# A change to a kernel

A Trainium2 kernel in raw Bass. Each change is traced through the code before it is run; then its result is given, and at the end why.

## The inputs

From the reference program:

~~~python
D_MODEL = 1024
BATCH = 1
SEQ = 512
DEPTH = 1
N_MEM = 256
ATTN_HEADS = 8
ATTN_HEAD_DIM = D_MODEL // 16
DILATED_PATTERNS = ((128, 1), (512, 4), (2048, 16))
RET_HEADS = 4
RET_QK_DIM = D_MODEL // 16
RET_V_DIM = D_MODEL // 8
RET_CHUNK = 128
RET_BASE_EXP = 5
ATTN_WIDTH = ATTN_HEADS * ATTN_HEAD_DIM
RET_QK_WIDTH = RET_HEADS * RET_QK_DIM
RET_V_WIDTH = RET_HEADS * RET_V_DIM
MIX_WIDTH = ATTN_WIDTH + RET_V_WIDTH
IN_PROJ_COLS = 3 * ATTN_WIDTH + 2 * RET_QK_WIDTH + 2 * RET_V_WIDTH
MEM_HEADS = 4
MEM_HEAD_DIM = D_MODEL // MEM_HEADS
N_GROUPS = 4
EXPERTS_PER_GROUP = 8
N_EXPERTS = N_GROUPS * EXPERTS_PER_GROUP
EXPERT_TOP_K = 2
EXPERT_FF = D_MODEL // 2
MOE_BLOCK = 128
NORM_EPS = 1e-6
GN_EPS = 1e-5
NEG_INF = -1e30
DEPTH_2 = 2
HEAD_DIM = 64
ROPE_DIM = HEAD_DIM // 4
ROPE_THETA = 500000.0
Q_BLOCK = 128
LN_EPS = 1e-5
DIFF_HEADS = 4
NSA_HEADS = 8
NSA_KV_HEADS = 2
NSA_CMP_LEN = 32
NSA_CMP_STRIDE = 16
NSA_CMP_HIDDEN = 256
NSA_SEL_LEN = 64
NSA_TOPK = 8
def setup_inputs(seed=0):
    out = dict(first_inputs(seed))
    for name, value in second_inputs(seed + 1).items():
        if name != "x":
            out[name + "_2"] = value
    return out
def setup_inputs(seed=0):
    import zlib
    import numpy as np
    out = dict(_drawn_inputs(seed))
    spreads = {}
    factors = {'attn_q_norm_w': 3.138,
     'attn_k_norm_w': 3.233,
     'norm_mem_w': 4.135,
     'mem_q_norm_w': 3.411,
     'mem_k_norm_w': 4.126,
     'diff_subln_2': 90.962,
     'nsa_pe_2': 42.257,
     'nsa_cmp_b1_2': 195.605,
     'nsa_cmp_w1_2': 3.467}
    for name, (base, spread) in spreads.items():
        noise = np.random.default_rng([zlib.crc32(name.encode()), seed]).standard_normal(out[name].shape)
        drawn = base * np.exp(spread * noise) if base else spread * noise
        out[name] = jnp.asarray(drawn.astype(out[name].dtype))
    for name, factor in factors.items():
        out[name] = (out[name] * factor).astype(out[name].dtype)
    return out
~~~

## The kernel

This version passes the check below. Parts that the changes do not touch are left out, as marked.

~~~python
import math
from contextlib import ExitStack
import numpy as np
import concourse.bass as bass
from concourse import mybir
F32 = mybir.dt.float32
FR = mybir.dt.float32r
I32 = mybir.dt.int32
U32 = mybir.dt.uint32
ALU = mybir.AluOpType
ACT = mybir.ActivationFunctionType
AX = mybir.AxisListType.X
# ... lines 13 to 36 left out
class Engine:
# ... lines 38 to 45 left out
    def wait_ge(self, sem, value):
        if self.passed.get(sem.name, 0) < value:
            self.e.wait_ge(sem, value)
            self.passed[sem.name] = value
# ... lines 50 to 53 left out
class Tally:
# ... lines 55 to 63 left out
    def tick(self, *key):
        self.n += self.step
        if Tally.counting:
            assert key not in self.value, (self.name, key)
            self.value[key] = self.n
        assert self.value[key] == self.n, (self.name, key)
        return self.sem, self.step
    def at(self, *key):
        return self.sem, self.value.get(key, 1) if Tally.counting else self.value[key]
# ... lines 73 to 77 left out
        self.banks = banks
# ... lines 79 to 82 left out
        self.turn = {}
# ... lines 84 to 91 left out
        self.turn[of] = n + 1
# ... lines 93 to 110 left out
        return tuple(self.banks.index(self.where[key]) for key in keys)
# ... lines 112 to 128 left out
    half = 8
# ... lines 130 to 153 left out
def weight_units(a):
# ... lines 155 to 163 left out
    def mlp(layer):
        up, down = a["mlp_w_up_2"][layer], a["mlp_w_down_2"][layer]
# ... lines 166 to 196 left out
        self.prior, used = [], {}
# ... lines 198 to 202 left out
        self.landed = [Tally(nc, f"{name}_landed{r}", 16) for r in range(RAW)]
# ... lines 204 to 215 left out
    def __init__(self, key, n, q, keys, values, tab, bank, rows, at, spot, full=False,
                 table=None, more=None):
# ... lines 218 to 223 left out
        self.bank = bank
        self.rows = rows
        self.at = at
# ... lines 227 to 233 left out
        self.T = Engine(nc, nc.tensor, "pe")
# ... lines 235 to 237 left out
        self.Y = Engine(nc, nc.sync, "sp")
# ... lines 239 to 273 left out
        rows = [also(f"tmp{i}", [P, D]) for i in range(2)]
# ... lines 275 to 278 left out
        self.banks = Banks([ctx.enter_context(nc.psum_tensor(f"PB{i}", [P, 512], F32)) for i in range(8)])
# ... lines 280 to 285 left out
        self.x1 = Blocks(nc, "e", slots, NPAIR, [0, 2, 3, 5, 6, 4])
# ... lines 287 to 313 left out
        def on(name, step=1):
# ... lines 315 to 349 left out
def sp_send(k, upto):
    w = k.w
    while w.sent < upto:
# ... lines 353 to 356 left out
        k.Y.e.dma_start(w.rows(u).rearrange("p (k n) -> p k n", k=kt), src).then_inc(*w.landed[u % RAW].tick(u))
# ... lines 358 to 360 left out
def act_cut(k, u, part=None):
    w = k.w
    at = half_of(part, w.units[u][0] * w.units[u][1])
    k.A.wait_ge(*w.landed[u % RAW].at(u))
    if w.prior[u] is not None:
        k.A.wait_ge(*w.freed[w.prior[u]])
    k.A.e.activation(w.splits[w.split_of[u]][0][:, at], w.rows(u)[:, at], ACT.Copy).then_inc(
        *(w.half_hi if part == 0 else w.hi).tick(u))
def dve_cut(k, u, part=None):
    w = k.w
    at = half_of(part, w.units[u][0] * w.units[u][1])
    wh, wl = w.splits[w.split_of[u]]
    k.V.wait_ge(*(w.half_hi if part == 0 else w.hi).at(u))
    k.V.e.tensor_tensor(wl[:, at], w.rows(u)[:, at], wh[:, at].bitcast(F32), ALU.subtract).then_inc(
        *(w.half_lo if part == 0 else w.lo).tick(u))
def products(te, bank, terms, start, stop):
    for n, (l, r) in enumerate(terms):
        ins = te.matmul(bank, l, r, start=(start and n == 0), stop=(stop and n == len(terms) - 1), skip_group_check=True)
# ... lines 379 to 383 left out
        ins = te.matmul(bank, l, r, start=(n == 0), stop=(n == len(pairs) - 1))
# ... lines 385 to 388 left out
        ins = k.T.e.transpose(bank[0:s.shape[1], 128 * n:128 * n + m], s, k.ident[0:m, 0:m])
    return ins
def stay_awake(k, n):
    bank = k.banks.next(k.T)
    for _ in range(n):
        k.T.e.transpose(bank[:, 0:128], k.ident[:], k.ident[:])
def first_of(e):
    return e[0].key[1] if isinstance(e[0], Tile) else e
def blocks_of(rows, n=8):
    return [rows[:, 128 * c:128 * c + 128] for c in range(n)]
UPWARDS = [(0, 0), (0, 1), (0, 2), (1, 0), (0, 3), (1, 1), (1, 2), (1, 3)]
DOWNWARDS = [(0, 3), (0, 2), (0, 1), (1, 1), (0, 0), (1, 0), (1, 2), (1, 3)]
# ... lines 401 to 403 left out
    T, done, (FH, FL) = k.T, k.projected, feats or (k.FH, k.FL)
# ... lines 405 to 407 left out
    for n, (half, i) in enumerate(steps):
# ... lines 409 to 415 left out
        at = slice(128 * i, 128 * i + 128)
# ... lines 417 to 419 left out
        ins = products(T.e, k.banks[name, p, i][:, 0:m], terms, half == 0, half == 1)
# ... lines 421 to 442 left out
def pe_features(k, site, i, rows, of=Banks.ALL):
    for half in range(2):
        bank = k.banks.take(k.T, (site, i, half), k.feat_lo.at(site, i, half), of=of)
# ... lines 446 to 448 left out
    for half in range(2):
# ... lines 450 to 455 left out
    for half in range(2):
# ... lines 457 to 463 left out
    k.A.e.activation(rows, src, ACT.Square, accum_out=k.rstat[site, i]).then_inc(*k.squared.tick(site, i))
# ... lines 465 to 476 left out
def act_heads(k, site, n, bank, ready, scale=1.0):
# ... lines 478 to 512 left out
    bank = k.banks.take(k.T, ("turn",) + key, k.piece.at(*key), of=Banks.FLIPS)
# ... lines 514 to 522 left out
    banks = [k.banks.take(k.T, ("scores",) + t.key, k.peaked.at(*t.key)) for t in pair]
    for t, bank in zip(pair, banks):
        ins = k.T.e.matmul(bank[:, 0:t.n], t.q, t.keys, start=True, stop=(t.more is None))
        if t.more is None:
            ins.then_inc(*k.scored.tick(*t.key))
    for t, bank in zip(pair, banks):
# ... lines 529 to 554 left out
    bank = k.banks.take(k.T, ("weights",) + t.key, copied(k, t))
# ... lines 556 to 579 left out
    ins = ve.reciprocal(rec, d)
# ... lines 581 to 583 left out
        ins = ve.tensor_tensor(r3, r3, k.gates[:, key[1], 12 * key[2]:12 * key[2] + 12].rearrange(
            "p (h b) -> p b h", b=3)[:, 1:3, :], ALU.mult)
    elif key[0] == "dn1":
        V.settle(ins)
        ins = ve.tensor_scalar(rec[:, 4:8], rec[:, 4:8], k.lam[:, 2:3], None, ALU.mult)
    ins.then_inc(*k.dve_step.tick("over", *key))
def pe_apply(k, pair):
    T, ops = k.T, []
# ... lines 592 to 602 left out
        t, (at, l, r, first, last) = pair[c], ops[c][n]
        ins = T.e.matmul(k.banks["sums", *t.bank[0]][t.rows, at], l, r, start=first, stop=last, skip_group_check=True)
# ... lines 605 to 609 left out
    T, t = k.T, pair[1]
    key = t.bank[0]
    bank = k.banks.take(T, ("over",) + key, k.act_step.at("over", *key))
    T.wait_ge(*k.dve_step.at("over", *key))
    for c, rows, col in columns(overs(k, t)):
        ins = T.e.matmul(bank[rows, 128 * c:128 * c + 128], col, k.ident[:], start=True, stop=True, skip_group_check=True)
# ... lines 616 to 646 left out
        for lag, what in ((0, "score"), (1, "weigh"), (2, "turn"), (3, "apply")):
            if 0 <= s - lag < len(seq):
                yield what, seq[s - lag]
        for lag, what in ((3, "finish"), (4, "even"), (5, "store"), (6, "rest")):
# ... lines 651 to 702 left out
def pe_mix(k):
    T, te = k.T, k.T.e
# ... lines 705 to 708 left out
        for half in range(2):
            bank = k.banks.take(T, ("mix", i, half), k.gained.at(i, half))
            flips(k, bank, blocks_of(k.X[:, i, :])[4 * half:4 * half + 4]).then_inc(*k.feat_turned.tick("mix", i, half))
    def turn(p):
        def after(i):
# ... lines 714 to 719 left out
        return after
    for p in range(6):
        pe_project(k, "w_in", p, 2 * p, NT, lambda i: featured(k, "mix", i), mix_until(k, p),
                   after=(turn(p - 1) if p else None))
# ... lines 724 to 726 left out
        for half in range(2):
# ... lines 728 to 757 left out
def dve_mix(k):
    V, ve = k.V, k.V.e
    V.wait_ge(*k.om_in[0].at("mix"))
    for i in range(NT):
        for half in range(2):
# ... lines 763 to 766 left out
        for half in range(2):
            V.wait_ge(*k.feat_hi.at("mix", i, half))
            sl = (slice(None), slice(4 * half, 4 * half + 4), slice(128 * i, 128 * i + 128))
            ve.tensor_tensor(k.FL[sl], mix_features(k, i, half), k.FH[sl].bitcast(F32),
                             ALU.subtract).then_inc(*k.feat_lo.tick("mix", i, half))
        if i in (0, 2):
            dve_cut(k, i // 2)
# ... lines 774 to 778 left out
    for p in range(6):
        if p < 5:
            dve_cut(k, 2 * p + 2)
# ... lines 782 to 800 left out
        if p < 5:
            dve_cut(k, 2 * p + 3)
# ... lines 803 to 808 left out
def pool_mix(k):
    a, sm, ge = k.a, k.m_small, k.G.e
    k.G.wait_ge(*k.x_in[3].at())
    for n, (dst, src) in enumerate(((sm[:, 0:64], a["attn_q_norm_w"][0]), (sm[:, 64:128], a["attn_k_norm_w"][0]),
# ... lines 813 to 820 left out
    Y, a = k.Y, k.a
# ... lines 822 to 847 left out
def pe_ret_scores(k, g, part):
    T = k.T
    if (g, part) == (0, 0):
        T.wait_ge(*k.rk_out.at(3))
    for j in (2 * part, 2 * part + 1):
        banks = [k.banks.take(T, ("rs", h, j), k.ret_decayed.at(h, j)) for h in (2 * g, 2 * g + 1)]
        for b, bank in zip((0, 64), banks):
# ... lines 855 to 857 left out
    T = k.T
    bank = k.banks.take(T, ("ret", h), k.ret_normed.at(h), hold=True)
# ... lines 860 to 863 left out
        ins = group(T.e, bank[:, 128 * i:128 * i + 128],
                    [(ret_weights(k, h, j)[:, 128 * i:128 * i + 128], k.rv[:, j, 128 * h:128 * h + 128]) for j in range(4)])
# ... lines 866 to 873 left out
def dve_ret_decayed(k, g, part):
    V = k.V
    for j in (2 * part, 2 * part + 1):
# ... lines 877 to 887 left out
        ins = ve.bn_stats(st[:, 6 * i:6 * i + 6], ob[:, 128 * i:128 * i + 128])
    V.settle(ins)
    for i in range(4):
        ins = ve.bn_aggr(st[:, 24 + 2 * i:26 + 2 * i], st[:, 6 * i:6 * i + 6])
# ... lines 892 to 894 left out
def act_ret_normed(k, h):
    A, ob, st, rows = k.A, k.banks["ret", h], k.stat[:, 16:64], k.ret_rows
# ... lines 897 to 899 left out
    for i in range(4):
        at = slice(128 * i, 128 * i + 128)
        ins = A.e.activation(rows[:, at], ob[:, at], ACT.Identity, bias=st[:, 40 + i:41 + i], scale=st[:, 36 + i:37 + i])
# ... lines 903 to 917 left out
def pe_dilated(k):
    T, u0 = k.T, k.start["w_out"]
# ... lines 920 to 922 left out
    def turn_mem(i):
        if i < 2:
            pe_features(k, "mem", i, k.tmp[i], of=Banks.FLIPS)
    first = out(0, steps=UPWARDS, early=3, after=turn_mem)
    T.wait_ge(*k.piece.at("mix", 1, 3))
    T.wait_ge(*k.panel_v.at("mix", 2, 3))
    for what, e in walk(k.seq1):
        stay_awake(k, {("apply", 8): 8, ("apply", 24): 14, ("turn", 28): 10, ("apply", 28): 6}.get((what, first_of(e)), 0))
        if not isinstance(e[0], Tile):
            kind, i = e
            if kind == "two" and what == "score":
                pe_ret_scores(k, *i)
            elif kind == "ret" and what == "turn":
                pe_ret_sums(k, i)
            elif kind == "ret" and what == "store":
                k.banks.release(("ret", i))
            elif kind == "out" and what == "score":
                next(first)
# ... lines 941 to 944 left out
        elif what == "apply":
# ... lines 946 to 949 left out
        elif what == "score":
# ... lines 951 to 955 left out
    finish(first)
    finish(out(1))
def act_dilated(k):
    A = k.A
    A.wait_ge(*k.projected.at("w_in", 5, 3))
    for what, e in walk(k.seq1):
        if not isinstance(e[0], Tile):
            kind, i = e
            if kind == "dec" and what == "apply":
# ... lines 965 to 968 left out
            elif kind == "mem" and what == "score":
# ... lines 970 to 974 left out
            elif kind == "cut" and what == "apply":
# ... lines 976 to 984 left out
        elif what == "score":
# ... lines 986 to 1014 left out
def dve_dilated(k):
    V = k.V
    V.wait_ge(*k.projected.at("w_in", 5, 3))
    for what, e in walk(k.seq1):
        if not isinstance(e[0], Tile):
            kind, i = e
            if kind == "dec" and what == "apply":
                dve_dec(k, i)
            elif kind == "two" and what == "score":
                dve_ret_decayed(k, *i)
            elif kind == "ret" and what == "apply":
# ... lines 1026 to 1028 left out
            elif kind == "mem" and what == "score":
                dve_mean(k, "mem", i)
            elif kind == "mem" and what == "apply":
# ... lines 1032 to 1035 left out
            elif kind == "cut" and what == "even":
                dve_cut(k, k.start["w_out"] + i)
        elif what == "turn":
            dve_weights(k, e)
        elif what == "score":
# ... lines 1041 to 1049 left out
def dve_add(k, name, half, i, scale):
    V, ve = k.V, k.V.e
    xs, bank = k.X[:, i, 512 * half:512 * half + 512], k.banks[name, half, i]
    V.wait_ge(*k.projected.at(name, half, i))
    if scale is None:
        ins = ve.tensor_tensor(xs, xs, bank[:], ALU.add)
    else:
        ins = ve.scalar_tensor_tensor(out=xs, in0=xs, scalar=scale, in1=bank[:], op0=ALU.mult, op1=ALU.add)
    ins.then_inc(*k.res.tick(name, half, i))
    V.wait_ge(*k.res.at(name, half, i))
def dve_out(k):
# ... lines 1061 to 1063 left out
    dve_cut(k, u0 + 2)
# ... lines 1065 to 1067 left out
    dve_cut(k, u0 + 3)
    dve_cut(k, u0 + 4)
    dve_cut(k, u0 + 6)
    for i in range(NT):
        dve_add(k, "w_out", 1, i, None)
    dve_cut(k, u0 + 5)
def dve_out_ln(k, name, n):
    u0 = k.start[name]
    dve_cut(k, u0 + 2)
# ... lines 1077 to 1079 left out
    dve_cut(k, u0 + 3)
    for i in range(NT):
        dve_add(k, name, 1, i, ALPHA)
        dve_ln_center(k, n, i)
        if i == 2:
            dve_cut(k, u0 + 4, 0)
        if i in (1, 2):
            dve_features(k, ("ln", n), i - 1)
        if i == 2:
            dve_cut(k, u0 + 4, 1)
        dve_ln_scale(k, n, i)
        if i == 2:
            dve_cut(k, u0 + 5)
    dve_features(k, ("ln", n), 2)
    dve_features(k, ("ln", n), 3)
def pool_dilated(k):
# ... lines 1096 to 1107 left out
    for n, (dst, src) in enumerate(((k.mem_norms[:, 0:256], a["mem_q_norm_w"][0]),
# ... lines 1109 to 1112 left out
def sp_dilated(k):
    Y, a = k.Y, k.a
    Y.e.dma_start(k.om[1][:], a["norm_memkv_w"][0].partition_broadcast(P)).then_inc(*k.om_in[1].tick("memkv"))
    for n, (i, h) in enumerate(MIX_ORDER):
# ... lines 1117 to 1129 left out
def mem_tiles(k):
    seq = []
    k.groups["mem"] = [("mem", i, half) for i in range(NT) for half in range(2)]
    for i in range(NT):
        for h in range(4):
# ... lines 1135 to 1138 left out
            at = [slice(256 * (h % 2) + 128 * half, 256 * (h % 2) + 128 * half + 128) for half in range(2)]
            q = [k.e_qT[:, 2 * h + c, 128 * i:128 * i + 128] for c in range(2)]
            key = ("mem", i, h // 2)
            seq.append(Tile(("mem", n), 256, q[0], k.e_kT[:, 2 * h, :], values, k.zero, (key, evened(k, *key)),
                            slice(0, P), at, spot(k, n // 2, h % 2), full=(h % 2 == 1), more=(q[1], k.e_kT[:, 2 * h + 1, :])))
# ... lines 1144 to 1149 left out
def pe_memory(k):
    T = k.T
# ... lines 1152 to 1155 left out
    def turn(site, p, n):
        def after(i):
# ... lines 1158 to 1175 left out
    first = mem_out(k, 0, steps=[(0, 0), (1, 0), (0, 1), (0, 2), (1, 1), (0, 3), (1, 2), (1, 3)], early=3)
    for what, e in walk(k.seq2):
# ... lines 1178 to 1230 left out
    for what, e in walk(k.seq2):
# ... lines 1232 to 1278 left out
    for what, e in walk(k.seq2):
# ... lines 1280 to 1303 left out
    Y, a = k.Y, k.a
# ... lines 1305 to 1319 left out
    k.acts, k.aT, k.sig = [nsp[c][:] for c in (0, 1)], [nsp[c][:] for c in (2, 3)], [k.ptr[c][:] for c in (0, 1)]
# ... lines 1321 to 1344 left out
def pe_router(k):
    T, te, u0 = k.T, k.T.e, k.start["w_mo"]
# ... lines 1347 to 1349 left out
        for half in range(2):
# ... lines 1351 to 1363 left out
    finish(mem_out(k, 1, after=behind, steps=BY_TILE))
# ... lines 1365 to 1368 left out
    stay_awake(k, 24)
    bank = k.banks.take(T, ("count",), k.dve_step.at("places", "marked"))
    T.wait_ge(*k.dve_step.at("router", "chosen"))
    ones, strict = k.tri[:, 511:639], k.tri[:, 383:511]
    te.matmul(bank[:, 0:128], strict, k.ms, start=True, stop=True, skip_group_check=True)
    for c in (3, 2, 1):
        ins = te.matmul(bank[:, 128 - 32 * c:128], ones, k.ms[:, 0:c, :], start=False, stop=True, skip_group_check=True)
    ins.then_inc(*k.pe_step.tick("count"))
    bank = k.banks.take(T, ("total",), k.dve_step.at("router", "count"))
    ins = group(te, bank[:, 0:32], [(ones, k.ms[:, i, :]) for i in range(NT)])
    ins.then_inc(*k.pe_step.tick("total"))
    pe_places(k, "places", 0, NPAIR, k.pe_step, k.dve_step)
def pe_places(k, what, w, n, pe_step, dve_step, marked=None):
    T = k.T
    bank = k.banks.take(T, (what,), dve_step.at(what, "rows"))
    T.wait_ge(*dve_step.at(marked or what, "marked"))
    for m in range(8):
        for side in range(2):
            ins = T.e.matmul(bank[64 * side:64 * side + 64, 0:n], k.slot1[:, m, :], k.token1[:, m, w, side:2 * n:2],
                             start=(m == 0), stop=(m == 7), skip_group_check=True)
# ... lines 1389 to 1405 left out
def dve_router(k):
    V, ve, u0 = k.V, k.V.e, k.start["w_mo"]
    dve_cut(k, u0 + 2)
    dve_cut(k, u0 + 3)
# ... lines 1410 to 1430 left out
        ins = ve.max(k.gm[:, i, :], k.g8[:, i, :])
    V.settle(ins)
    for i in range(NT):
        ins = ve.max_index(k.gi[:, i, :], k.gm[:, i, :], k.g8[:, i, :])
# ... lines 1435 to 1471 left out
    dve_clean(k, k.x1, 0)
# ... lines 1473 to 1508 left out
def sp_router(k):
    Y, a, x, mo = k.Y, k.a, k.x1, k.start["w_mo"]
    Y.wait_ge(*k.w.freed[mo - 1])
    sp_load(k, x, 0)
    Y.wait_ge(*k.w.lo.at(mo + 1))
    sp_load(k, x, 1)
# ... lines 1515 to 1519 left out
    for n, (dst, src) in enumerate(((k.tri, a["c_tri"]), (k.iota, a["c_iota"]), (k.tokv, a["c_tok"]),
                                    (k.gainT, a["l_moe"]), (k.cap, a["c_cap"]))):
        Y.e.dma_start(dst, src).then_inc(*k.c3_in.tick(5 + n))
    sp_load(k, x, 2)
    sp_load(k, x, 3)
    Y.wait_ge(*k.w.lo.at(mo + 3))
    sp_load(k, x, 4)
    for i in range(NT):
        if i == 3:
            Y.wait_ge(*k.projected.at("w_mo", 1, 3))
            sp_load(k, x, 5)
            sp_load(k, x, 6)
        Y.wait_ge(*k.rowed.at("moe", i))
        Y.e.dma_start(k.hd[128 * i:128 * i + 128, :], k.xg[i % 3]).then_inc(*k.hd_out[i].tick())
    sp_load(k, x, 7)
    Y.wait_ge(*x.gathered[0].at(0))
    sp_load(k, x, 8)
class Blocks:
    def __init__(self, nc, name, slots, pairs, last):
# ... lines 1539 to 1541 left out
        self.loads = [(which, 0) for which in ("gate", "up")]
        for n in range(1, pairs + 1):
            self.loads += [("gate", n), ("up", n)] * (n < pairs) + [("down", n - 1)]
        self.loads = [(which, n, side) for which, n in self.loads for side in range(2)]
        order = [u % len(slots) for u in range(len(self.loads) - len(last))] + last
        self.slot_of = dict(zip(self.loads, order))
        self.prior = [max((w for w in range(u) if order[w] == order[u]), default=None) for u in range(len(order))]
        self.landed = [on(f"landed{c}", 16) for c in range(len(slots))]
        self.gathered = [on(f"gathered{c}", 16) for c in range(3)]
        self.fed_turned, self.multiplied, self.at_turned = on("fed_turned"), on("multiplied"), on("at_turned")
        self.fed_a, self.fed_v, self.gated = on("fed_a"), on("fed_v"), on("gated")
        self.acted, self.at_out, self.y_a, self.y_v = on("acted"), on("at_out"), on("y_a"), on("y_v")
        self.begun = on("begun")
        self.cleaned, self.marked, self.summed, self.added = on("cleaned"), on("marked"), on("summed"), on("added")
    def weights(self, which, n, side):
        rows = 4 if which == "down" else 8
        return self.slots[self.slot_of[which, n, side]].rearrange("p (k n) -> p k n", k=rows)
def sp_load(k, x, u, part=None):
    which, n, side = x.loads[u]
    if x.prior[u] is not None:
        k.Y.wait_ge(*(x.begun if part == 0 else x.multiplied).at(*x.loads[x.prior[u]]))
    name, rows = {"gate": ("w_exp_gate", 8), "up": ("w_exp_up", 8), "down": ("w_exp_down", 4)}[which]
    w, e = k.a[name][0], 2 * n + side
    if x is k.x1:
        src = w[e].rearrange("(p k) n -> p k n", k=rows)
    elif Tally.counting:
        src = w[0].rearrange("(p k) n -> p k n", k=rows)
    else:
        if e not in k.eid:
            k.eid[e] = k.nc.sync.value_load(k.over_i[0:1, e:e + 1], min_val=0, max_val=NEXP - 1)
        src = w[bass.ds(k.eid[e], 1)].rearrange("e (p k) n -> (e p) k n", k=rows)
    at = slice(0, rows) if part is None else slice(rows // 2 * part, rows // 2 * part + rows // 2)
    k.Y.e.dma_start(x.weights(which, n, side)[:, at, :], src[:, at, :]).then_inc(
        *x.landed[x.slot_of[x.loads[u]]].tick(*((u, "first") if part == 0 else (u,))))
def pe_blocks(k, x):
    T, m = k.T, x.pairs
    def turn(n):
        T.wait_ge(*x.cleaned.at(n))
        for half in range(2):
            bank = k.banks.take(T, ("fed", n, half), (x.fed_v if half else x.fed_a).at(n))
            flips(k, bank, [k.xg[n % 3][:, 4 * half + c::8] for c in range(4)]).then_inc(*x.fed_turned.tick(n, half))
    def product(n, which, lhs, rows, banks):
        for side in range(2):
            u = x.loads.index((which, n, side))
            T.wait_ge(*x.landed[x.slot_of[which, n, side]].at(u))
        ws = [x.weights(which, n, side) for side in range(2)]
        for half, bank in enumerate(banks):
            at = slice(512 * half, 512 * half + 512)
            for c in range(rows):
                for side in range(2):
                    ins = T.e.matmul(bank[64 * side:64 * side + 64, :], lhs[:, 128 * c + 64 * side:128 * c + 64 * side + 64],
                                     ws[side][:, c, at], start=(c == 0), stop=(c == rows - 1), skip_group_check=True)
                    if (half, c) == (len(banks) - 1, rows - 1):
                        ins.then_inc(*x.multiplied.tick(which, n, side))
                    elif x is k.x1 and n == 0 and which != "down" and c == rows // 2 - 1:
                        ins.then_inc(*x.begun.tick(which, n, side))
    def give_back(n):
        T.wait_ge(*x.marked.at(n))
        for i in range(NT):
            for half in range(2):
                T.wait_ge(*x.y_v.at(n, half))
                bank, at = k.banks.take(T, ("sum", n, i, half), x.added.at(n, i, half)), slice(512 * half, 512 * half + 512)
                to = k.stands[:, 128 * i:128 * i + 128]
                group(T.e, bank[:], [(to, k.y_hi[:, at]), (to, k.y_lo[:, at])]).then_inc(*x.summed.tick(n, i, half))
    def give_back_last():
        n = m - 1
        todo = [(i, half) for i in range(NT) for half in range(2)]
        def part(i, half, last):
            bank, at = k.banks["sum", n, i, half], slice(512 * half, 512 * half + 512)
# ... lines 1611 to 1613 left out
        def begin(i, half):
            T.wait_ge(*x.y_v.at(n - 1, half))
            k.banks.take(T, ("sum", n, i, half), x.added.at(n, i, half))
            part(i, half, False)
        def end(i, half):
            T.wait_ge(*x.y_v.at(n, half))
            part(i, half, True).then_inc(*x.summed.tick(n, i, half))
# ... lines 1621 to 1629 left out
    if x is k.x1:
        stay_awake(k, 56)
    turn(0)
    for n in range(m + 1):
        if n < m:
# ... lines 1635 to 1637 left out
            product(n, "gate", k.xT[n % 2], 8, [bank])
        if n == 0 and x is k.x1:
# ... lines 1640 to 1647 left out
            give_back(n - 2)
        if n < m:
            product(n, "up", k.xT[n % 2], 8, [k.banks.take(T, ("up", n), x.acted.at(n))])
        if n:
            banks = [k.banks.take(T, ("y", n - 1, half), x.y_v.at(n - 1, half)) for half in range(2)]
            T.wait_ge(*x.at_out.at(n - 1))
            product(n - 1, "down", k.aT[(n - 1) % 2], 4, banks)
    give_back_last()
def act_blocks(k, x):
    A, ae, m = k.A, k.A.e, x.pairs
    def feed(n):
        A.wait_ge(*x.fed_turned.at(n, 0))
        if n >= 2:
            A.wait_ge(*x.multiplied.at("up", n - 2, 1))
        ae.activation(k.xT[n % 2][:, 0:512], k.banks["fed", n, 0][:], ACT.Copy).then_inc(*x.fed_a.tick(n))
    def high(n):
        last = n == m - 1
        A.wait_ge(*x.multiplied.at("down", n, 1))
# ... lines 1666 to 1669 left out
        for half in range(2):
            at = slice(512 * half, 512 * half + 512)
            ae.activation((k.end_hi if last else k.y_hi)[:, at], k.banks["y", n, half][:], ACT.Copy).then_inc(
                *x.y_a.tick(n, half))
    if x is k.x1:
# ... lines 1675 to 1677 left out
    for n in range(m + 1):
        if n:
            A.wait_ge(*x.at_turned.at(n - 1))
            if n >= 3:
                A.wait_ge(*x.multiplied.at("down", n - 3, 1))
            ae.activation(k.aT[(n - 1) % 2], k.banks["at", n - 1][:], ACT.Copy).then_inc(*x.at_out.tick(n - 1))
        if n < m:
            A.wait_ge(*x.multiplied.at("gate", n, 1))
# ... lines 1686 to 1692 left out
        if x is k.x1 and n == m:
            act_cut(k, k.start["after"])
        if n not in (0, m - 1):
            high(n - 1)
    if x is k.x1:
        act_cut(k, k.start["after"] + 1)
def dve_blocks(k, x):
    V, ve, m = k.V, k.V.e, x.pairs
    def feed(n):
        V.wait_ge(*x.fed_turned.at(n, 1))
        if n >= 2:
            V.wait_ge(*x.multiplied.at("up", n - 2, 1))
# ... lines 1705 to 1722 left out
    def low(n):
        hi, lo = (k.end_hi, k.end_lo) if n == m - 1 else (k.y_hi, k.y_lo)
        for half in range(2):
            sl = slice(512 * half, 512 * half + 512)
# ... lines 1727 to 1730 left out
    if x is k.x1:
        dve_gates(k, "gates", NPAIR, k.pe_step, k.dve_step)
    for n in range(m + 1):
# ... lines 1734 to 1743 left out
        if x is k.x1 and n == m:
            dve_cut(k, k.start["after"])
        if n < m:
            V.wait_ge(*x.gated.at(n))
            V.wait_ge(*x.multiplied.at("up", n, 1))
            if n >= 2:
                V.wait_ge(*x.at_turned.at(n - 2))
            ve.scalar_tensor_tensor(out=k.acts[n % 2], in0=k.sig[n % 2], scalar=k.row_gate[:, n:n + 1], in1=k.banks["up", n][:],
                                    op0=ALU.mult, op1=ALU.mult).then_inc(*x.acted.tick(n))
        if n not in (0, m - 1):
            low(n - 1)
    add(m - 1)
    if x is k.x1:
        dve_cut(k, k.start["after"] + 1)
def pool_blocks(k, x):
    m = x.pairs
    def gather(n):
        if n >= 3:
            k.G.wait_ge(*x.fed_turned.at(n - 3, 1))
        k.G.e.indirect_dma_start(k.xg[n % 3], None, k.hd, bass.IndirectOffsetOnAxis(ap=k.rows_u[:, n:n + 1], axis=0),
# ... lines 1764 to 1766 left out
def pool_experts(k):
    k.G.wait_ge(*k.dve_step.at("places", "rows"))
    pool_blocks(k, k.x1)
def sp_experts(k):
    x, a0 = k.x1, k.start["after"]
    for u in (9, 11):
        for part in range(2):
            sp_load(k, x, u, part)
            sp_load(k, x, u + 1, part)
    for u in range(13, len(x.loads)):
        sp_load(k, x, u)
    for slot, upto in ((1, a0 + 2), (4, a0 + 4)):
        k.Y.wait_ge(*x.multiplied.at(*[load for load in x.loads if x.slot_of[load] == slot][-1]))
        sp_send(k, upto)
def all_done(k, x, e):
    n = x.pairs - 1
    for t in (x.at_out.at(n), x.y_a.at(n, 1), x.summed.at(n, 3, 1), x.added.at(n, 3, 1)):
        e.wait_ge(*t)
def dve_more(k):
# ... lines 1786 to 1812 left out
    for w, v in enumerate((k.tokv, k.gate.rearrange("p c i -> p (c i)"))):
# ... lines 1814 to 1826 left out
def overflow(k):
    x = k.x2
    for e in k.all:
        all_done(k, k.x1, e)
# ... lines 1831 to 1842 left out
    for u in range(len(x.loads)):
        sp_load(k, x, u)
    for e in k.all:
        all_done(k, x, e)
def pe_combine(k):
    for i in range(NT):
        k.T.wait_ge(*k.x1.added.at(NPAIR - 1, i, 1))
        pe_features(k, "comb", i, k.X[:, i, :])
def act_combine(k):
    for i in range(NT):
        act_features(k, "comb", i)
def dve_combine(k):
    for i in range(NT):
        dve_features(k, "comb", i)
def ln_stat(k, n, i):
    c = 128 + 16 * i
    return k.stat[:, c:c + 16]
def dve_ln_half(k, n, i):
    k.V.e.bn_stats(ln_stat(k, n, i)[:, 0:6], k.X[:, i, 0:512])
def dve_ln_center(k, n, i):
    V, ve, ss, xs = k.V, k.V.e, ln_stat(k, n, i), k.X[:, i, :]
# ... lines 1864 to 1884 left out
def sp_ln(k, n):
    Y, layer, which = k.Y, n // 2, n % 2
    if n:
        Y.wait_ge(*k.ln_out.at(n - 1, 3))
    Y.e.dma_start(k.om[0][:], k.a["ln_gain_2"][layer, which].partition_broadcast(P)).then_inc(*k.om_in[0].tick("ln", n))
    Y.e.dma_start(k.om[1][:], k.a["ln_bias_2"][layer, which].partition_broadcast(P)).then_inc(*k.om_in[1].tick("ln", n))
def even_views(k):
# ... lines 1892 to 1919 left out
    k.double = {"four": [t[:] for t in k.nsp], "ks": [k.om[1][:, 256 * i:256 * i + 256] for i in range(NT)],
# ... lines 1921 to 1926 left out
def even_tiles(k):
    m, group, diff, nsa = 0, 0, {}, {}
    k.groups["nsa"] = [("nsa", i, g) for i in reversed(range(4)) for g in range(2)]
    for i in reversed(range(4)):
        n, seq = 128 * (i + 1), []
        for h in range(4):
            for c in range(2):
                def both(pt, i=i, h=h):
                    return [[(pt[:, 128 * j:128 * j + 128], k.va[:, j, 128 * h:128 * h + 128]) for j in range(i + 1)]]
                seq.append(Tile(("even", m), n, k.qaT[64 * c:64 * c + 64, h, 128 * i:128 * i + 128],
                                k.kaT[64 * c:64 * c + 64, h, 0:n], both, k.caus[:, 512 - n:512],
                                ((f"dn{c}", i), k.dve_step.at("apart", i)), slice(0, P),
                                [slice(128 * h, 128 * h + 128)], spot(k, group, 4 * c + h), full=(h == 3 and c == 1)))
# ... lines 1940 to 1942 left out
    for i, g in [key[1:] for key in k.groups["nsa"]]:
        n, seq = 128 * (i + 1), []
        for h0 in (4 * g, 4 * g + 2):
            for br, kk, vv in ((0, k.ksT, k.vs), (1, k.kwT, k.vw)):
                for h in (h0, h0 + 1):
                    b, at = 64 * (h % 2), 256 * br + 128 * (h // 2 % 2)
                    values = chunks(lambda j, g=g, vv=vv: vv[:, j, 64 * g:64 * g + 64], i + 1)
                    seq.append(Tile(("even", m), n, k.qnT[b:b + 64, h // 2, 128 * i:128 * i + 128], kk[b:b + 64, g, 0:n],
                                    values, k.caus[:, 512 - n:512], (("nsa", i, g), evened(k, "nsa", i, g)),
                                    slice(b, b + 64), [slice(at, at + 128)], spot(k, group, 4 * br + h % 4),
# ... lines 1953 to 1958 left out
    return ([("ks", 3)] + d3[0:2] + [("five", 0), ("five", 1), d3[2], ("five", 2), ("five", 3), d3[3], ("windows", 0), d2[0],
             ("windows", 1), ("hidden", 0), d2[1], ("hidden", 1), d2[2], ("hidden", 2), d2[3], ("hidden", 3), d1[0], d1[1],
             ("biased",), d1[2], ("small",), ("dn", 3), d1[3], ("kc",), d0[0], d0[1], ("dn", 2), d0[2], d0[3], ("few", 3)]
# ... lines 1962 to 1967 left out
def pe_doubled(k, which, i, until, of=Banks.ALL):
    bank = k.banks.take(k.T, (which, i), until, of=of)
    k.T.wait_ge(*k.kk_doubled.at(which, i))
    flips(k, bank, blocks_of(k.double[which][i], 4 if which == "four" else 2)).then_inc(*k.kk_turned.tick(which, i))
def pe_even(k):
# ... lines 1973 to 1975 left out
    def fours(i):
        pe_doubled(k, "four", i, k.kk_doubled.at("ks", i), Banks.FLIPS)
        if i:
            pe_doubled(k, "ks", i - 1, k.kk_out.at("ks", i - 1), Banks.FLIPS)
    after = {1: lambda i: turn(0, i), 2: lambda i: turn(1, i), 4: lambda i: turn(3, i), 5: fours}
# ... lines 1981 to 1986 left out
    for p in range(6):
        pe_project(k, "even", p, u0 + 2 * p, NT, lambda i: featured(k, "comb", i), until(p), after=after.get(p))
def pe_windows(k, q):
    T, u0 = k.T, k.start["compress"]
    if q == 0:
        k.banks.take(T, ("hidden",), k.dve_step.at("biased"), hold=True)
        T.wait_ge(*k.dve_step.at("windows", 1))
    units = [u0 + 2 * j + q // 2 for j in range(2)]
    for u in units:
        T.wait_ge(*k.w.landed[u % RAW].at(u))
    for c in range(4):
        step = 4 * q + c
        for j, u in enumerate(units):
            ins = T.e.matmul(k.banks["hidden",][64 * j:64 * j + 64, 0:256], k.windows[j][:, 64 * step:64 * step + 64],
                             k.w.rows(u).rearrange("p (k n) -> p k n", k=8)[:, step % 8, :], start=(step == 0),
                             stop=(step == 15), skip_group_check=True)
# ... lines 2003 to 2014 left out
def pe_few_scores(k, i):
# ... lines 2016 to 2018 left out
    for h in range(0, 8, 2):
        ins = T.e.matmul(bank[:, 32 * h:32 * h + 64], k.qnT[:, h // 2, 128 * i:128 * i + 128], k.kcT[:, h // 4].rearrange("p b n -> p (b n)"),
                         start=True, stop=True, skip_group_check=True)
# ... lines 2022 to 2026 left out
def pe_few_apply(k, i):
# ... lines 2028 to 2031 left out
    for h in range(0, 8, 2):
        g, r = h // 4, h % 4
        ins = T.e.matmul(bank[:, 64 * h:64 * h + 128], k.vcc[:, g, r:r + 2, :].rearrange("p r d -> p (r d)"),
                         k.few_T[i % 2][:, 128 * g:128 * g + 128], start=True, stop=True, skip_group_check=True)
    ins.then_inc(*k.pe_step.tick("few out", i))
def pe_even_attention(k):
    T, u0 = k.T, k.start["out_even"]
    def out(half, **kw):
        return projecting(k, "out_even", half, u0 + 2 * half, NT, lambda i: [k.mix_lo.at("dn", i), k.mix_lo.at("nsa", i, 1)],
                          lambda i: k.res.at("out_even", half, i), **kw)
    first = out(0, steps=DOWNWARDS, early=3)
    T.wait_ge(*k.piece.at("even", 3, 3))
    T.wait_ge(*k.panel_v.at("even", 3))
    for what, e in walk(k.seq3):
        stay_awake(k, {("score", ("ks", 3)): 10, ("turn", ("biased",)): 10, ("score", 26): 8,
                       ("turn", ("few", 2)): 8}.get((what, first_of(e)), 0))
        if not isinstance(e[0], Tile):
            kind, i = e[0], e[-1]
            if kind == "dn" and what == "turn":
                bank = k.banks.take(T, ("dn_rows", i), k.mix_lo.at("dn", i))
                T.wait_ge(*k.dn_rows.at(i))
                flips(k, bank, blocks_of(k.tmp[i % 2], 4)).then_inc(*k.dn_turned.tick(i))
            elif kind == "ks" and what == "score":
                pe_doubled(k, "ks", i, k.kk_out.at("ks", i))
# ... lines 2056 to 2059 left out
            elif kind == "biased" and what == "turn":
# ... lines 2061 to 2070 left out
            elif kind == "few" and what == "score":
# ... lines 2072 to 2074 left out
            elif kind == "few" and what == "apply":
                pe_few_apply(k, i)
            elif kind == "out" and what == "score":
                next(first)
        elif what == "apply":
# ... lines 2080 to 2083 left out
        elif what == "score":
            ready = []
            if e[0].bank[0][0] == "nsa":
                ready = [k.kk_out.at("ks", 3), k.kk_out.at("kw", 3)]
# ... lines 2088 to 2096 left out
    finish(first)
    finish(out(1, steps=BY_TILE, behind=pe_ln_behind(k, 0)))
def act_even(k):
# ... lines 2100 to 2104 left out
    for p in range(6):
        if p < 5:
            act_cut(k, u0 + 2 * p + 2)
        for i in range(NT):
# ... lines 2109 to 2118 left out
            elif p == 5:
                act_fours(k, i)
                if i:
                    act_doubled(k, "ks", i - 1)
                A.wait_ge(*k.kk_doubled.at("ks", i))
# ... lines 2124 to 2136 left out
def act_doubled(k, which, i):
    dst = k.ksT if which == "ks" else k.kwT
    k.A.wait_ge(*k.kk_turned.at(which, i))
    k.A.e.activation(dst[:, 0:2, 128 * i:128 * i + 128], k.banks[which, i][:, 0:256].rearrange("p (k t) -> p k t", k=2),
                     ACT.Copy).then_inc(*k.kk_out.tick(which, i))
def act_even_attention(k):
    A, ae = k.A, k.A.e
    for what, e in walk(k.seq3):
        if not isinstance(e[0], Tile):
# ... lines 2146 to 2149 left out
            elif kind == "ks" and what == "score":
                act_doubled(k, "ks", i)
            elif kind == "five" and what == "apply":
                act_doubled(k, "kw", i)
            elif kind == "biased" and what == "weigh":
                A.wait_ge(*k.dve_step.at("biased"))
                ae.activation(k.hrow, k.hrow, ACT.Gelu_apprx_tanh).then_inc(*k.act_step.tick("gelu"))
            elif kind == "small" and what == "apply":
                act_values(k)
            elif kind == "few" and what == "score":
# ... lines 2160 to 2167 left out
            elif kind == "few" and what == "apply":
# ... lines 2169 to 2173 left out
            elif kind == "cut" and what == "apply":
# ... lines 2175 to 2178 left out
        elif what == "score":
# ... lines 2180 to 2189 left out
def rotate(k, x3, cos, sin, scr, nh):
    ve, np_ = k.V.e, x3.shape[0]
    x1, x2, n = x3[:, :, 0:8], x3[:, :, 8:16], 8 * nh
# ... lines 2193 to 2195 left out
    ve.tensor_tensor(q[0], x1, c, ALU.mult)
    ve.tensor_tensor(q[1], x2, s, ALU.mult)
    ve.tensor_tensor(q[2], x2, c, ALU.mult)
    k.V.settle(ve.tensor_tensor(q[3], x1, s, ALU.mult))
    ve.tensor_tensor(x1, q[0], q[1], ALU.subtract)
# ... lines 2201 to 2204 left out
def dve_even(k):
# ... lines 2206 to 2216 left out
    for p in range(6):
        if p < 5:
            dve_cut(k, u0 + 2 * p + 2)
# ... lines 2220 to 2237 left out
        if p < 5:
            dve_cut(k, u0 + 2 * p + 3)
def dve_fours(k, i):
# ... lines 2241 to 2250 left out
    twice(k, k.double["ks"][i], rows[:, 256:384]).then_inc(*k.kk_doubled.tick("ks", i))
# ... lines 2252 to 2345 left out
def dve_even_attention(k):
    V, ve = k.V, k.V.e
    for what, e in walk(k.seq3):
        if not isinstance(e[0], Tile):
# ... lines 2350 to 2356 left out
            elif kind == "biased" and what == "score":
                V.wait_ge(*k.pe_step.at("windows", 3))
                ve.tensor_tensor(k.hrow, k.banks["hidden",][:, 0:256], k.b1, ALU.add).then_inc(*k.dve_step.tick("biased"))
# ... lines 2360 to 2398 left out
def pool_even(k):
    G, ge = k.G, k.G.e
    G.wait_ge(*k.x1.multiplied.at(*k.x1.loads[90]))
    ge.memset(k.cs[:, :, :, 511:528], 0.0).then_inc(*k.pool_step.tick("even"))
    G.wait_ge(*k.kk_turned.at("ks", 3))
# ... lines 2404 to 2412 left out
def sp_even(k):
    Y, a = k.Y, k.a
    loads = [(k.rope, a["c_rope"].rearrange("(i p) c -> p i c", p=P)), (k.caus, a["c_caus"]),
# ... lines 2416 to 2421 left out
    Y.wait_ge(*k.x1.summed.at(NPAIR - 1, 3, 1))
# ... lines 2423 to 2428 left out
def pe_mlp(k, layer):
    T, te, w = k.T, k.T.e, k.w
    feats = ("ln", 2 * layer)
    for c in range(2):
        u0 = k.start["mlp", layer, c]
        for j in range(4):
            first = (c, j) == (0, 0)
# ... lines 2436 to 2470 left out
        for half in range(2):
# ... lines 2472 to 2478 left out
            for q, i in steps:
# ... lines 2480 to 2487 left out
                if q == 3:
                    ins.then_inc(*k.projected.tick("down", layer, c, half, i))
# ... lines 2490 to 2495 left out
def act_mlp(k, layer):
    A, ae, end = k.A, k.A.e, len(k.w.units)
    for c in range(2):
        u0 = k.start["mlp", layer, c]
        for j in range(4):
            act_cut(k, u0 + 2 * j + 2)
            act_cut(k, u0 + 2 * j + 3)
            if c == 1 and j == 0:
                A.wait_ge(*k.projected.at("down", layer, 0, 1, 3))
# ... lines 2505 to 2524 left out
def dve_mlp(k, layer):
    V, ve, end, n_ln = k.V, k.V.e, len(k.w.units), 2 * layer + 1
    for c in range(2):
        u0 = k.start["mlp", layer, c]
        for j in range(4):
            dve_cut(k, u0 + 2 * j + 2)
            dve_cut(k, u0 + 2 * j + 3)
            if c == 1 and j == 0:
                V.wait_ge(*k.projected.at("down", layer, 0, 1, 3))
# ... lines 2534 to 2543 left out
        for half in range(2):
            for q in range(3 if (c, half) != (1, 1) else 2):
                dve_cut(k, u0 + 10 + 4 * half + q)
            for i in range(NT):
                xs = k.X[:, i, 512 * half:512 * half + 512]
                V.wait_ge(*k.projected.at("down", layer, c, half, i))
# ... lines 2550 to 2601 left out
def pe_odd(k):
# ... lines 2603 to 2635 left out
    first = out(0, steps=DOWNWARDS, early=3)
# ... lines 2637 to 2764 left out
def sp_odd(k):
    Y, a = k.Y, k.a
    Y.wait_ge(*k.projected.at("down", 0, 1, 1, 3))
# ... lines 2768 to 2774 left out
def sp_store(k):
    Y = k.Y
# ... lines 2777 to 2897 left out
~~~

## The check

Each version is built for the chip and then run in the instruction-level simulator with its race detector on. The run must end, and the outputs must be finite and agree with the reference within bounds. A version can fail by a data race, a semaphore race, a deadlock, NaN or inf, wrong values, a read of memory that it has not written, or a refusal by the build. The simulator fills memory that was never written with NaN and refuses most reads of bytes that still belong to an earlier tile.

## Change 1, to the kernel above

~~~diff
--- before.py
+++ after.py
@@ -1559,7 +1559,8 @@
 def sp_load(k, x, u, part=None):
     which, n, side = x.loads[u]
     if x.prior[u] is not None:
-        k.Y.wait_ge(*(x.begun if part == 0 else x.multiplied).at(*x.loads[x.prior[u]]))
+        prior = x.loads[x.prior[u]]
+        k.Y.wait_ge(*(x.begun if part == 0 and prior[1] == 0 else x.multiplied).at(*prior))
     name, rows = {"gate": ("w_exp_gate", 8), "up": ("w_exp_up", 8), "down": ("w_exp_down", 4)}[which]
     w, e = k.a[name][0], 2 * n + side
     if x is k.x1:
@@ -1580,10 +1581,26 @@
         for half in range(2):
             bank = k.banks.take(T, ("fed", n, half), (x.fed_v if half else x.fed_a).at(n))
             flips(k, bank, [k.xg[n % 3][:, 4 * half + c::8] for c in range(4)]).then_inc(*x.fed_turned.tick(n, half))
-    def product(n, which, lhs, rows, banks):
+    def landed(which, n, *part):
         for side in range(2):
             u = x.loads.index((which, n, side))
-            T.wait_ge(*x.landed[x.slot_of[which, n, side]].at(u))
+            T.wait_ge(*x.landed[x.slot_of[which, n, side]].at(u, *part))
+    def last_product(lhs, rows, banks):
+        n, parted = m - 1, ("first",) if x is k.x1 else ()
+        ws = [x.weights("down", n, side) for side in range(2)]
+        landed("down", n, *parted)
+        for c in range(rows):
+            if c == rows // 2:
+                landed("down", n)
+            for half, bank in enumerate(banks):
+                at = slice(512 * half, 512 * half + 512)
+                for side in range(2):
+                    ins = T.e.matmul(bank[64 * side:64 * side + 64, :], lhs[:, 128 * c + 64 * side:128 * c + 64 * side + 64],
+                                     ws[side][:, c, at], start=(c == 0), stop=(c == rows - 1), skip_group_check=True)
+                    if (half, c) == (1, rows - 1):
+                        ins.then_inc(*x.multiplied.tick("down", n, side))
+    def product(n, which, lhs, rows, banks):
+        landed(which, n)
         ws = [x.weights(which, n, side) for side in range(2)]
         for half, bank in enumerate(banks):
             at = slice(512 * half, 512 * half + 512)
@@ -1651,7 +1668,10 @@
         if n:
             banks = [k.banks.take(T, ("y", n - 1, half), x.y_v.at(n - 1, half)) for half in range(2)]
             T.wait_ge(*x.at_out.at(n - 1))
-            product(n - 1, "down", k.aT[(n - 1) % 2], 4, banks)
+            if n == m:
+                last_product(k.aT[(n - 1) % 2], 4, banks)
+            else:
+                product(n - 1, "down", k.aT[(n - 1) % 2], 4, banks)
     give_back_last()
 def act_blocks(k, x):
     A, ae, m = k.A, k.A.e, x.pairs
@@ -1753,8 +1773,6 @@
         if n not in (0, m - 1):
             low(n - 1)
     add(m - 1)
-    if x is k.x1:
-        dve_cut(k, k.start["after"] + 1)
 def pool_blocks(k, x):
     m = x.pairs
     def gather(n):
@@ -1773,8 +1791,11 @@
         for part in range(2):
             sp_load(k, x, u, part)
             sp_load(k, x, u + 1, part)
-    for u in range(13, len(x.loads)):
+    for u in range(13, len(x.loads) - 2):
         sp_load(k, x, u)
+    for part in range(2):
+        for u in range(len(x.loads) - 2, len(x.loads)):
+            sp_load(k, x, u, part)
     for slot, upto in ((1, a0 + 2), (4, a0 + 4)):
         k.Y.wait_ge(*x.multiplied.at(*[load for load in x.loads if x.slot_of[load] == slot][-1]))
         sp_send(k, upto)
@@ -1854,6 +1875,8 @@
 def dve_combine(k):
     for i in range(NT):
         dve_features(k, "comb", i)
+        if i == 1:
+            dve_cut(k, k.start["after"] + 1)
 def ln_stat(k, n, i):
     c = 128 + 16 * i
     return k.stat[:, c:c + 16]
~~~

### Trace

1. The diff, in order.
- `sp_load`: names `prior = x.loads[x.prior[u]]`. A part-0 load now waits on `begun` only if the prior load's pair is 0, otherwise on `multiplied`.
- `pe_blocks`: a helper `landed(which, n, *part)`, and a new `last_product` with c outermost, over both "y" banks. It waits on `landed` in two steps for `x1`. `product` calls the helper.
- The call for `n == m` goes to `last_product`.
- `dve_blocks`: `dve_cut(after + 1)` is removed from the end.
- `sp_experts`: the last two loads are each sent in two parts, on slot semaphores `x.landed[...]`.
- `dve_combine`: the removed `dve_cut(after + 1)` now follows feature tile i = 1.

2. Numbers. There are 32 experts, so 16 pairs for `x1`. `loads` holds 2 entries, then 3 for each of n = 1..15, then 1: 48 entries, and 96 with both sides. Entry 47 is ("down", 15), so u = 94 and 95 are its two sides. `last` gives u = 90..95 the slots 0, 2, 3, 5, 6, 4. So u = 94 uses slot 6 and u = 95 uses slot 4. The router loads u = 0..8 and `sp_experts` starts at 9 with parts whose priors must be `begun` keys of gate 0 and up 0. That fits nine slots, with u = 9..12 having priors 0..3.

3. Does the wait selection in `sp_load` still find a key? With nine slots, the prior of 94 is 87 (87 % 9 = 6), entry 43 = ("down", 13, 1). The prior of 95 is 85, entry 42 = ("up", 14, 1). Neither has pair 0, so both parts wait on `multiplied`, which `product` ticks. For u = 9..12 part 0 the prior has pair 0 and `begun` is used as before. With `part=None` the first condition is false and `multiplied` is used. This closes: no missing key, and the old occupants are finished before either half is overwritten.

4. Are the part slices right? "down" has rows = 4, so part 0 is `slice(0, 2)` and part 1 is `slice(2, 4)`. `last_product` reads `ws[side][:, c, at]` for c = 0, 1 after the first wait and c = 2, 3 after `if c == rows // 2: landed("down", n)`. The slices and the reads agree.

5. Is accumulation altered by the new loop order? For c = 0, half 0 then half 1, sides 0 and 1 each run with `start=True`. The halves are different banks. The sides write partitions 0..63 and 64..127, which are different quadrants. The Trainium skill's PSUM page has `first_mm` clear only the bank and quadrants written, so no group clears another. Each group gets c = 0..3 in order and its stop at c = 3. Values are the same.

6. Is `multiplied` ticked in the same order? At (half, c) = (1, 3), side 0 then side 1 tick, as in `product`. Matmuls complete in program order, and half 0 at c = 3 is issued before these ticks. `high(15)` waits for ("down", 15, 1), which covers both banks. Closed.

7. What do the two waits on `landed` mean? `sp_load` ends with `.tick(*((u, "first") if part == 0 else (u,)))`. Let slot 6's semaphore stand at V once u = 87 has landed. Part 0 of u = 94 is assigned V + 16, and part 1 is assigned V + 32. Slot 4's semaphore has the same form for u = 95. The Tally records (94, "first") in the counting pass, so the key exists, and the values agree with the DMA order.

8. Can another DMA's increments meet the wait for V + 16? The new loop is
`for part in range(2): for u in range(len(x.loads) - 2, len(x.loads)): sp_load(k, x, u, part)`.
SP issues 94 part 0, 95 part 0, 94 part 1, 95 part 1. Before 94 part 1, `sp_load` asks for `multiplied` of prior 87, the value SP has already passed for part 0. `Engine.wait_ge` emits nothing for a value already passed. No wait on part 0's landing or on the tensor engine's "first" wait stands between them. Both halves of u = 94 can therefore be in flight on one semaphore.

9. Does the shared SP queue order them? The DMA page of the Trainium skill says that each engine's completion adds 1 separately, that completion is not FIFO per issuing engine, and that a wait can pass early when two DMAs in flight share one semaphore. With 128 partitions each half uses 16 engines. If engines 0..7 have finished both halves, they have contributed 16 while engines 8..15 have delivered nothing. The semaphore reads V + 16 and the tensor engine passes `landed("down", n, *parted)`. It then reads rows c = 0, 1 of partitions whose part-0 bytes are still being written. The wait at V + 16 is thus one that different increments can meet.

10. Did the older split loads have this form? For u = 9..12, the parts also share the slot semaphore and may both be in flight. The only tensor wait, though, was `.at(u)`, the full total after both, which no partial mix can satisfy. The key (u, "first") was ticked but never waited on in the printed lines. The new use is the first wait on an intermediate value, so the earlier pattern does not cover it.

11. Could something else stop part 1 from starting before the tensor engine reaches its wait? That engine waits for `at_out(15)` before `last_product`, which only makes both halves more likely to have been issued. It does not order part 1's increments after the V + 16 wait. The suspicion stands, on slot 6 and on slot 4.

12. Is there a deadlock on SP? The waits are the same two `multiplied` values as for unsplit loads, and the later `sp_send` waits for the last loads of slots 1 and 4. Slot 4's last load is still u = 95, whose tick is present. No cycle appears.

13. The overflow blocks `x2`: `parted` is empty, so `landed("down", n)` is called twice with the same value and the second is elided. Its loads are unsplit. Closed.

14. The moved cut. `act_cut(after + 1)` stays in `act_blocks`, so `w.hi` is supplied. `w.lo` still ticks after + 1 following after, and before `dve_even` cuts after + 2. The "even" projection is the visible reader of these units, and it comes after the combine phase. `dve_features` needs `feat_hi` from `act_combine`, and the printed combine code shows no dependence on `w.lo`. The slot/`upto` pairs (1, a0 + 2) and (4, a0 + 4) suggest four raw places filled before the overflow. RAW and `sp_send`'s body are left out, so the exact reuse distance cannot be confirmed, but no printed line makes a cycle.

15. Weighing. Indices, PSUM groups, ticks and the moved cut close. The fault is the "first" wait on `landed` of slots 6 and 4, where the second half's DMA can supply increments meant for the first. It depends on no data and exists in the main `x1` path. It also implies an unordered read of the weights, but the ambiguous wait is met first. The forecast is a semaphore race at the last down product.

Verdict before the run: it fails with a semaphore race (chance of passing: 10 in 100).

### Result

The version failed with a semaphore race.

~~~text
SemaphoreRace: PE (I-4302) waits for semaphore $120 e_landed6 >= 176, which can be met by SP (I-7122) (incremented it to 176) and also by SP (I-7124) (incremented it to 192): on hardware the wait may pass after either.
~~~

## Trying a fix

Steps 8 and 9 found this fault. PE waits for `e_landed6` >= 176, the first half of u = 94; I-7122 raises it to 176 and I-7124, the second half, to 192, both possibly in flight. Slot 4 (u = 95) repeats it. The first halves need a semaphore that the second halves do not increment.

~~~diff
--- before.py
+++ after.py
@@ -1573,6 +1573,7 @@
         src = w[bass.ds(k.eid[e], 1)].rearrange("e (p k) n -> (e p) k n", k=rows)
     at = slice(0, rows) if part is None else slice(rows // 2 * part, rows // 2 * part + rows // 2)
+    count = 1 if part == 0 and n == x.pairs - 1 else x.slot_of[which, n, side]
     k.Y.e.dma_start(x.weights(which, n, side)[:, at, :], src[:, at, :]).then_inc(
-        *x.landed[x.slot_of[x.loads[u]]].tick(*((u, "first") if part == 0 else (u,))))
+        *x.landed[count].tick(*((u, "first") if part == 0 else (u,))))
 def pe_blocks(k, x):
     T, m = k.T, x.pairs
@@ -1582,12 +1583,15 @@
             bank = k.banks.take(T, ("fed", n, half), (x.fed_v if half else x.fed_a).at(n))
             flips(k, bank, [k.xg[n % 3][:, 4 * half + c::8] for c in range(4)]).then_inc(*x.fed_turned.tick(n, half))
-    def landed(which, n, *part):
+    def landed(which, n):
         for side in range(2):
             u = x.loads.index((which, n, side))
-            T.wait_ge(*x.landed[x.slot_of[which, n, side]].at(u, *part))
+            T.wait_ge(*x.landed[x.slot_of[which, n, side]].at(u))
     def last_product(lhs, rows, banks):
-        n, parted = m - 1, ("first",) if x is k.x1 else ()
+        n = m - 1
         ws = [x.weights("down", n, side) for side in range(2)]
-        landed("down", n, *parted)
+        if x is k.x1:
+            T.wait_ge(*x.landed[1].at(len(x.loads) - 1, "first"))
+        else:
+            landed("down", n)
         for c in range(rows):
             if c == rows // 2:
~~~

Slot 1's semaphore ends its own loads at u = 82, value 176. SP issues 94 and 95 only after `multiplied` of 87, later than PE's wait for 82. Their first halves raise it to 208, and PE waits only for that full total, the form already used for u = 10. Slots 6 and 4 then count one second half each. No semaphore is added. What remains is the moved cut: left-out buffers might overlap there, a fault the first message could have hidden. Chance of passing: 80 in 100.

The patched version passed the check.

The run confirms that the patch cures the race: the first halves now count on `x.landed[1]`, apart from the second halves, and both halves may still be in flight. The split, `last_product` and the moved cut all stay, and nothing of the change is given up. A separate semaphore is not the only cure that the "need" in the cause suggests: holding part 1 back until PE has passed its wait, or until part 0's full increment has arrived, would also serve. No run tested the moved cut alone, and the patched version was not run on a chip.

## Why change 1 failed

The rule is on the Trainium skill's DMA page: up to 16 engines each add 1 on their own, so two DMAs in flight on one semaphore can pass a wait early. A chip could be harmed: eight engines done with both halves give 16 while the other eight have not delivered rows c = 0, 1 (not run). Before the change the last two loads went whole, and the split loads were awaited only at their full total.

The trace in hindsight. The forecast was right. Step 8 decided it, with step 9 giving the mechanism. Step 7's V recounts to 160. Step 10 rightly separates the older split, whose intermediate value is not waited on in the printed lines. Step 2's nine slots rested on the left-out slot list; ten earlier loads on slot 6 agree with the message. Step 14 leaned on left-out lines and a guess about raw places; the patched version keeps the moved cut and passed, so the check found no fault in it.

To carry over. When a load is split into several DMAs on one semaphore and a consumer gains a wait for the first part only, check that the later part is issued only after that wait has passed or after the first part's full increment has arrived, or that the two parts count on different semaphores; a wait for the full total is not exposed in this way.
